# A change to a kernel

A Trainium2 kernel in Tile. Each change is traced through the code before it is run; then its result is given, and at the end why.

## The inputs

From the reference program:

~~~python
D_MODEL = 4096
BATCH = 1
SEQ = 256
DEPTH = 1
MIX_WIDTH = D_MODEL
CONV_WIDTH_CH = MIX_WIDTH // 2
ATTN_HEADS = 16
HEAD_DIM = 128
ATTN_WIDTH = ATTN_HEADS * HEAD_DIM
CONV_KERNEL = 31
DILATED_PATTERNS = ((128, 1), (512, 4), (2048, 16))
ATTN_BLOCK = 128
REL_BUCKETS = 32
REL_MAX_DISTANCE = 1024
NORM_EPS = 1e-6
LN_EPS = 1e-5
NEG_INF = -1e30
IN_SPLITS = (CONV_WIDTH_CH, CONV_WIDTH_CH, CONV_WIDTH_CH,
             ATTN_WIDTH, ATTN_WIDTH, ATTN_WIDTH, ATTN_WIDTH)
IN_WIDTH = sum(IN_SPLITS)
kernel_name = "hybrid_conformer_conv_dilated_window_attn_encoder"
_drawn_inputs = setup_inputs
def setup_inputs(seed: int = 0) -> dict:
    key = jax.random.key(seed)
    ks = jax.random.split(key, 12)
    f32 = jnp.float32
    x = jax.random.normal(ks[0], (BATCH, SEQ, D_MODEL), f32)
    norm_g = 1.0 + 0.02 * jax.random.normal(ks[1], (DEPTH, D_MODEL), f32)
    w_in = jax.random.normal(ks[2], (DEPTH, D_MODEL, IN_WIDTH), f32) * D_MODEL ** -0.5
    q_norm_g = 1.0 + 0.02 * jax.random.normal(ks[3], (DEPTH, HEAD_DIM), f32)
    k_norm_g = 1.0 + 0.02 * jax.random.normal(ks[4], (DEPTH, HEAD_DIM), f32)
    rel_bias = 0.5 * jax.random.normal(ks[5], (REL_BUCKETS, ATTN_HEADS), f32)
    conv_w = jax.random.normal(ks[6], (DEPTH, CONV_KERNEL, CONV_WIDTH_CH), f32) * CONV_KERNEL ** -0.5
    conv_b = 0.02 * jax.random.normal(ks[7], (DEPTH, CONV_WIDTH_CH), f32)
    conv_ln_g = 1.0 + 0.02 * jax.random.normal(ks[8], (DEPTH, CONV_WIDTH_CH), f32)
    conv_ln_b = 0.02 * jax.random.normal(ks[9], (DEPTH, CONV_WIDTH_CH), f32)
    w_out = jax.random.normal(ks[10], (DEPTH, MIX_WIDTH, D_MODEL), f32) * MIX_WIDTH ** -0.5
    return {"x": x, "norm_g": norm_g, "w_in": w_in, "q_norm_g": q_norm_g, "k_norm_g": k_norm_g,
            "rel_bias": rel_bias, "conv_w": conv_w, "conv_b": conv_b, "conv_ln_g": conv_ln_g,
            "conv_ln_b": conv_ln_b, "w_out": w_out}
def setup_inputs(seed=0):
    import zlib
    import numpy as np
    out = dict(_drawn_inputs(seed))
    spreads = {}
    factors = {'norm_g': 7.086,
     'q_norm_g': 8.0,
     'k_norm_g': 8.0,
     'conv_b': 5.978,
     'conv_ln_g': 8.0,
     'conv_ln_b': 8.0}
    for name, (base, spread) in spreads.items():
        noise = np.random.default_rng([zlib.crc32(name.encode()), seed]).standard_normal(out[name].shape)
        drawn = base * np.exp(spread * noise) if base else spread * noise
        out[name] = __import__('jax').numpy.asarray(drawn.astype(out[name].dtype))
    for name, factor in factors.items():
        out[name] = (out[name] * factor).astype(out[name].dtype)
    return out
~~~

## The kernel

This version passes the check below.

~~~python
import math
from collections import deque
from contextlib import ExitStack
import numpy as np
import concourse.bass as bass
import concourse.tile as tile
from concourse import mybir
from concourse._compat import with_exitstack
F32 = mybir.dt.float32
F32R = mybir.dt.float32r
AF = mybir.ActivationFunctionType
ALU = mybir.AluOpType
AX = mybir.AxisListType
P = 128
S = 256
D = 4096
KT = D // P
NH = 16
DH = 128
CW = 2048
TAPS = 31
MID = TAPS // 2
NORM_EPS = 1e-6
LN_EPS = 1e-5
SCALE = DH ** -0.5
NEG = -1e30
RB = 32
NDEL = 2 * S
PRODUCT = 227
FILL, SAVED = ((0.95, 0.72), (0.96, 0.93)), (700, 700)
RAW = 3
LANDING = 8500
SETTLED = 3000
C4 = 16
XN_LOAD = {1 + (5 * c + 1) // 2: c for c in range(8)}
XN_SQUARE = {n + 5 + s: (c, s) for n, c in XN_LOAD.items() for s in range(2)}
EVAC_TABLE = {"conv": AF.Sigmoid, "agv": AF.Silu, "gate": AF.Silu}
C_VAL, C_GLU, C_GATE, C_Q, C_K, C_V, C_AG = (2048 * i for i in range(7))
GROUPS = [("conv", cb, C_GLU + 512 * cb, C_VAL + 512 * cb) for cb in range(4)]
GROUPS += [("gate", gp, C_GATE + 1024 * gp, C_GATE + 1024 * gp + 512) for gp in range(2)]
for _kind, _hg in zip("kkakakaa", (0, 1, 0, 2, 1, 3, 2, 3)):
    if _kind == "k":
        GROUPS.append(("qk", _hg, C_Q + 512 * _hg, C_K + 512 * _hg))
    else:
        GROUPS.append(("agv", _hg, C_AG + 512 * _hg, C_V + 512 * _hg))
N_IN = len(GROUPS)
GROUPS += [("out", og, 1024 * og, 1024 * og + 512) for og in range(4)]
FUSED_IN = range(2, 8)
FUSED = [(2, 4, 6, 8, 10) if g in FUSED_IN else () for g in range(N_IN)]
FUSED += [range(3)] + 3 * [range(7)]
ORDERS = N_IN * [range(16)]
ORDERS += [(3, 4, 5, 8, 9, 10, 11, 12, 13, 14, 15, 6, 0, 1, 2, 7)]
ORDERS += 3 * [(8, 9, 0, 10, 1, 11, 2, 3, 12, 4, 5, 13, 6, 14, 15, 7)]
W_SLOTS, W_MORE = 4, 4
VECS = {"conv_b": 0, "ln_g": 16, "ln_b": 32, "q_g": 48, "k_g": 49}
def _relative():
    bucket, pattern = np.zeros(NDEL, np.int64), np.zeros(NDEL, np.float32)
    half, exact, dmax = RB // 2, RB // 4, 1024
    for m in range(NDEL):
        d = S - m
        n = abs(d)
        if n < exact:
            b = n
        else:
            b = exact + int(
                np.float32(np.log(np.float32(n) / np.float32(exact)))
                / np.float32(math.log(dmax / exact))
                * np.float32(half - exact)
            )
            b = min(b, half - 1)
        b += half if d > 0 else 0
        bucket[m] = b
        c = int(n <= 64) + int(n % 4 == 0 and n <= 256) + int(n % 16 == 0 and n <= 1024)
        pattern[m] = math.log(c) if c else NEG
    return bucket, pattern
NONE, ONE, TWO = ((0, 0),), ((1, 0),), ((0, 2), (1, 0))
class Lane:
    def __init__(self, width, engines=(0, 1)):
        self.gens = deque()
        self.width = width
        self.engines = engines
    def add(self, gen):
        self.gens.append(gen)
    def step(self, left, spend):
        spent = 0
        for gen in list(self.gens)[: self.width]:
            if any(left[i] <= 0 for i in self.engines):
                break
            try:
                cost = next(gen) or 0
            except StopIteration:
                self.gens.remove(gen)
                continue
            cost = cost if isinstance(cost, tuple) else (cost, 0)
            spend(*cost)
            spent += sum(cost)
        return spent
@with_exitstack
def layer_kernel(
    ctx: ExitStack,
    tc: tile.TileContext,
    x,
    x_cols,
    w,
    vecs,
    conv_w,
    bias_rows,
    y,
):
    nc = tc.nc
    xs = x[0].rearrange("(s p) d -> p s d", p=P)
    state = {"side": "side", "taps": True}
    const = ctx.enter_context(tc.tile_pool(name="const", bufs=1))
    sb = ctx.enter_context(tc.tile_pool(name="sb", bufs=1))
    ps = ctx.enter_context(tc.tile_pool(name="ps", bufs=1, space=bass.MemoryType.PSUM))
    def t4(name):
        return sb.tile([P, 4, 256], F32, tag="c4", bufs=C4, name=name)
    def t2(name):
        return sb.tile([P, 512], F32, tag="t2", bufs=6, name=name)
    def h2(name):
        return t2(name).rearrange("p (a b) -> p a b", a=2)
    def side(name):
        return ps.tile([P, 512], F32, tag=state["side"], bufs=4, name=name)
    ones = const.tile([P, P], F32, name="ones")
    nc.vector.memset(ones, 1.0 / CW)
    def rsqrt(src, shape, mul, eps, name, wait=True):
        n = int(np.prod(shape[1:]))
        tag, bufs = ("rs_small", 6) if n <= 32 else ("rs_big", 5)
        v = sb.tile(shape, F32, tag=tag, bufs=bufs, name=name + "v")
        r = sb.tile(shape, F32, tag=tag, bufs=bufs, name=name + "r")
        t = sb.tile(shape, F32, tag=tag, bufs=bufs, name=name + "t")
        cost = 160 + n
        nc.vector.tensor_scalar(v, src, mul, eps, op0=ALU.mult, op1=ALU.add)
        yield cost
        if wait:
            yield from settled()
        nc.scalar.activation(r, v, AF.Sqrt)
        yield 0, 1400 + n
        if wait:
            yield from settled()
        nc.vector.reciprocal(r, r)
        nc.vector.tensor_mul(t, r, r)
        yield 3 * cost
        nc.vector.tensor_mul(t, t, v)
        nc.vector.tensor_scalar(t, t, -0.5, 1.5, op0=ALU.mult, op1=ALU.add)
        nc.vector.tensor_mul(r, r, t)
        yield 3 * cost
        return r
    warm = const.tile([P, 1], F32, name="warm")
    first_x = const.tile([P, KT + S], F32, name="first_x")
    g_cols = first_x[:, 0:KT]
    vec_cols = const.tile([P, 50], F32, name="vec_cols")
    def col(nm, i=0):
        return vec_cols[:, VECS[nm] + i : VECS[nm] + i + 1]
    n_pairs = KT // 2
    groups, n_in = GROUPS, N_IN
    NG = len(groups)
    left, now = [0, 0], [0]
    def spend(dve, act=0):
        left[0] -= dve
        left[1] -= act
    def landing():
        end = now[0] + LANDING
        while now[0] < end:
            yield
    def settled():
        end = now[0] + SETTLED
        while now[0] < end:
            yield
    def credit(ns):
        for i in range(2):
            left[i] += FILL[state["taps"]][i] * ns
        now[0] += ns
    raw_tiles = {}
    def load_pair(j, cuts=(0, 2048), between=None):
        g, jj = divmod(j, n_pairs)
        if g >= NG:
            return
        jj = ORDERS[g][jj]
        if groups[g][0] == "out":
            jj = (jj + n_pairs // 2) % n_pairs
        rt = sb.tile([P, 2048], F32, tag="raw", bufs=RAW, name=f"raw{j}")
        raw_tiles[j] = rt.rearrange("p (k c) -> p k c", k=2)
        for lo, hi in zip(cuts, cuts[1:]):
            nc.sync.dma_start(rt[:, lo:hi], w[g, jj, :, lo:hi])
            if between and hi == 1024:
                between()
    xh, xl, xnh, xnl, xsum = {}, {}, {}, {}, {}
    def new_split(k, nm):
        h = sb.tile([P, S], F32R, tag="xh", bufs=KT, name=f"{nm}h{k}")
        l = sb.tile([P, S], F32R, tag="xl", bufs=KT, name=f"{nm}l{k}")
        return h, l
    ss = const.tile([P, 2, 8], F32, name="ss")
    xT, x_chunks = {}, {}
    def load_xT(k0, n, queue):
        t = t4(f"xT{k0}")
        queue.dma_start(
            t[:, :n, :].rearrange("p a b -> p (a b)"),
            x_cols[:, KT + S * k0 : KT + S * (k0 + n)],
        )
        for i in range(n):
            xT[k0 + i] = t[:, i, :]
    def load_x(c):
        t = t4(f"x{c}").rearrange("p a b -> p (a b)").rearrange("p (s d) -> p s d", s=2)
        nc.sync.dma_start(t, xs[:, :, 512 * c : 512 * c + 512])
        x_chunks[c] = t
    def square_x(c, s):
        junk = t2(f"junk{c}_{s}")
        nc.scalar.activation(
            junk, x_chunks[c][:, s, :], AF.Square, accum_out=ss[:, s, c : c + 1]
        )
    def split_x(k):
        h, l = new_split(k, "x")
        src = xT.pop(k)
        nc.scalar.activation(h, src, AF.Copy, scale=g_cols[:, k : k + 1])
        nc.vector.scalar_tensor_tensor(
            l, src, g_cols[:, k : k + 1], h.bitcast(F32), op0=ALU.mult, op1=ALU.subtract
        )
        xh[k], xl[k] = h, l
        spend(480, 500)
    def split_xn(k):
        src = xT[k]
        nc.vector.scalar_tensor_tensor(
            src, src, g_cols[:, k : k + 1], state["rstd_row"], op0=ALU.mult, op1=ALU.mult
        )
        yield 480
        h, l = new_split(k, "n")
        nc.scalar.copy(h, src)
        yield 0, 400
        nc.vector.tensor_sub(l, src, h.bitcast(F32))
        xnh[k], xnl[k] = h, l
        yield 415
        if k % 2 and k // 2 in FUSED[FUSED_IN[0]]:
            yield from block_sums(k // 2, src_of=xT, parts=(xnh, xnl), out=xsum, name="xs")
    split_gens = deque()
    def split_more():
        for gen in list(split_gens)[:4]:
            cost = next(gen, None)
            if cost is None:
                split_gens.remove(gen)
            else:
                spend(*(cost if isinstance(cost, tuple) else (cost,)))
    def block_sums(j, src_of, parts, out, name):
        a11, a21, a12, a22 = (by_block(src_of[2 * j + k])[:, s] for k in range(2) for s in range(2))
        t = t2(f"{name}_{j}")
        s1, s2, s3, s4 = (
            t[:, P * i : P * i + P].rearrange("p (a i) -> p a i", a=4) for i in range(4)
        )
        nc.vector.tensor_sub(s1, a21, a22)
        nc.vector.tensor_sub(s2, s1, a11)
        yield 580
        nc.vector.tensor_sub(s3, a11, a21)
        nc.vector.tensor_add(s4, a12, s2)
        yield 580
        both = sb.tile([P, 2, 512], F32R, tag="c4", bufs=C4, name=f"{name}p{j}")
        nc.scalar.copy(both[:, 0], t)
        yield 0, 620
        nc.vector.tensor_sub(both[:, 1], t, both[:, 0].bitcast(F32))
        names = {
            f"s{i + 1}": [both[:, hl, P * i : P * i + P] for hl in range(2)] for i in range(4)
        }
        names["a11"] = [m[2 * j][:, :P] for m in parts]
        names["a12"] = [m[2 * j + 1][:, :P] for m in parts]
        names["a22"] = [m[2 * j + 1][:, P:] for m in parts]
        out[j] = names
        yield 690
    def by_block(ap):
        return ap.rearrange("p (s a i) -> p s a i", s=2, a=4) if len(ap.shape) == 2 else ap
    def finish_rstd():
        tot = const.tile([P, 2], F32, name="sstot")
        nc.vector.reduce_sum(tot, ss, axis=AX.X)
        r = yield from rsqrt(tot, [P, 2], 1.0 / D, NORM_EPS, "rx", wait=False)
        keep = const.tile([P, 2], F32, name="rstd")
        nc.vector.tensor_copy(keep, r)
        state["rstd"] = [keep[:, s : s + 1] for s in range(2)]
        flat = tc.dram_tile([2, P], F32, name="rstd_dram")
        for s in range(2):
            nc.sync.dma_start(flat[s, :].rearrange("(p o) -> p o", o=1), keep[:, s : s + 1])
        row = const.tile([P, S], F32, name="rstd_row")
        nc.sync.dma_start(
            row, bass.AP(tensor=flat.tensor, offset=flat.offset, ap=[[0, P], [1, S]])
        )
        state["rstd_row"] = row
    gqk = const.tile([P, 1], F32, name="gqk")
    wT = const.tile([P, 16, TAPS], F32, name="wT")
    bias_dram = tc.dram_tile([NH, NDEL], F32, name="bias_dram")
    def setup_gen():
        for _ in range(8):
            yield
        nc.sync.dma_start(vec_cols, vecs)
        nc.sync.dma_start(wT.rearrange("p a b -> p (a b)"), conv_w)
        for _ in range(4):
            yield
        nc.vector.tensor_mul(gqk, col("q_g"), col("k_g"))
        yield
        tb = t4("tb").rearrange("p a b -> p (a b)")[0:NH, :]
        nc.sync.dma_start(tb, bias_rows)
        for _ in range(4):
            yield
        nc.vector.tensor_add(tb[:, :NDEL], tb[:, :NDEL], tb[:, NDEL:])
        nc.sync.dma_start(bias_dram, tb[:, :NDEL])
        yield 600
    def twice(ap):
        return bass.AP(tensor=ap.tensor, offset=ap.offset, ap=[ap.ap[0], [0, 2], *ap.ap[1:]])
    aT, cT, mixA = {}, {}, {}
    conv_ready = {}
    def to_dram(srcs, n, name):
        ds = []
        for i, src in enumerate(srcs):
            ds.append(tc.dram_tile([P, 4 * n], F32, name=f"{name}d{i}"))
            nc.gpsimd.dma_start(ds[i], src)
        return ds
    def from_dram(ds, dsts, n):
        for d, dst in zip(ds, dsts):
            for b in range(4):
                nc.gpsimd.dma_start(
                    dst[32 * b : 32 * b + 32, :].rearrange("p (a n) -> p a n", a=4),
                    bass.AP(
                        tensor=d.tensor,
                        offset=d.offset + b * n,
                        ap=[[4 * n, 32], [P * n, 4], [1, n]],
                    ),
                )
    def through_dram(srcs, dsts, n, name):
        ds = to_dram(srcs, n, name)
        yield from landing()
        from_dram(ds, dsts, n)
        yield from landing()
    def flat(tile_):
        return tile_.rearrange("p a b -> p (a b)")
    def turn_blocks(tiles, name):
        out = []
        for i, tile_ in enumerate(tiles):
            tmp = flat(t4(f"{name}{i}"))
            view = tmp.rearrange("p (b t s i) -> p s t b i", b=4, t=4, s=2)
            for s in range(2):
                nc.vector.transpose(
                    view[:, s],
                    flat(tile_)[:, 512 * s : 512 * s + 512].rearrange(
                        "p (t b x) -> p t b x", t=4, b=4
                    ),
                )
                yield 700
            out.append(tmp)
        return out
    def turn_far(tiles, name):
        tmps = yield from turn_blocks(tiles, name)
        yield from through_dram(tmps, [flat(t) for t in tiles], 256, name)
    def near(far, name, **scale):
        t = t4(name)
        nc.scalar.activation(
            t.rearrange("p t (s a i) -> p (t s) a i", s=2, a=4),
            flat(far).rearrange("p (a t s i) -> p (t s) a i", a=4, t=4, s=2),
            AF.Copy, **scale,
        )
        return t
    def turned(tile_):
        v = flat(tile_).rearrange("p (a t s i) -> p t s a i", a=4, t=4, s=2)
        return [v[:, t] for t in range(4)]
    a_dram = {}
    def glu_post(cb, a):
        yield
        tmps = yield from turn_blocks([a], f"turn_a{cb}")
        a_dram[cb] = to_dram(tmps, 256, f"turn_a{cb}")
        yield from landing()
        conv_ready[cb] = True
    def fetch_gen(cb):
        while cb not in conv_ready:
            yield
        far = t4(f"far_a{cb}")
        from_dram(a_dram[cb], [flat(far)], 256)
        yield from landing()
        aT[cb] = near(far, f"a{cb}")
        yield 0, 1150
    taps, made = deque(), deque()
    cps = deque((const.tile([P, 4, S], F32, name=f"cp{i}"), 0) for i in range(2))
    def conv_range(k):
        return k - MID, max(0, MID - k), min(S, S + MID - k)
    def conv_products(cb):
        while cb not in cT:
            yield
        a = aT[cb]
        while taps and taps[-1][0] == cb:
            if not cps or cps[0][1] > now[0]:
                yield
                continue
            _, k = taps.pop()
            cp, _ = cps.popleft()
            sh, lo, hi = conv_range(k)
            for t in range(4):
                nc.scalar.activation(
                    cp[:, t, lo:hi], a[:, t, lo + sh : hi + sh], AF.Copy,
                    scale=wT[:, 4 * cb + t, k : k + 1],
                )
                if t == 3:
                    made.append((k, cp, now[0] + SETTLED))
                if t % 2:
                    yield 0, 1020
    def conv_gen(cb):
        while cb not in aT:
            yield
        a = aT[cb]
        c = t4(f"cT{cb}")
        for t in range(4):
            ch = 4 * cb + t
            nc.vector.tensor_scalar(
                c[:, t, :], a[:, t, :], wT[:, ch, MID : MID + 1], col("conv_b", ch),
                op0=ALU.mult, op1=ALU.add,
            )
            yield 410
        cT[cb] = c
        order = sorted((k for k in range(TAPS) if k != MID), key=lambda k: abs(k - MID))
        taps.extend((cb, k) for k in order)
        n_left = len(order)
        while n_left:
            if made and made[0][2] <= now[0]:
                k, cp, _ = made.popleft()
                _, lo, hi = conv_range(k)
                nc.vector.tensor_add(c[:, :, lo:hi], c[:, :, lo:hi], cp[:, :, lo:hi])
                cps.append((cp, now[0] + SETTLED))
                n_left -= 1
                yield 1225
            elif taps and left[0] > (0 if state["taps"] else 400):
                _, k = taps.popleft()
                sh, lo, hi = conv_range(k)
                n_left -= 1
                for t in range(4):
                    nc.vector.scalar_tensor_tensor(
                        c[:, t, lo:hi], a[:, t, lo + sh : hi + sh],
                        wT[:, 4 * cb + t, k : k + 1], c[:, t, lo:hi],
                        op0=ALU.mult, op1=ALU.add,
                    )
                    yield 470
            else:
                yield
            if n_left == 6 and cb < 3 and cb + 1 not in fetched:
                fetched.add(cb + 1)
                fetch_lane.add(fetch_gen(cb + 1))
        conv_done[cb] = True
    fetched = set()
    conv_done = {}
    def bcast4(ap):
        return bass.AP(tensor=ap.tensor, offset=ap.offset, ap=[ap.ap[0], [0, 4], [1, S]])
    def channel_mean(srcs, name, tot=None):
        tot = t4(name + "tot") if tot is None else tot
        for i, src in enumerate(srcs[1:]):
            nc.vector.tensor_add(tot, srcs[0] if i == 0 else tot, src)
            yield 1220
        flat = tot.rearrange("p a b -> p (a b)")
        for n in (512, 256):
            nc.vector.tensor_add(flat[:, :n], flat[:, :n], flat[:, n : 2 * n])
            yield 160 + n
        tot = flat[:, :S]
        yield
        yield
        while not state["side"]:
            yield
        pm = side(name + "pm")
        nc.tensor.matmul(pm[:, :S], ones, tot, start=True, stop=True)
        yield
        return pm
    ln_done = {}
    def ln_gen():
        while 3 not in conv_done:
            yield
        pm = yield from channel_mean([cT[cb] for cb in range(4)], "mu")
        mu = sb.tile([P, S], F32, tag="rs_big", bufs=5, name="mu")
        nc.scalar.copy(mu, pm[:, :S])
        yield 0, 400
        yield from settled()
        for cb in range(4):
            nc.vector.tensor_sub(cT[cb], cT[cb], bcast4(mu))
            yield 1220
        yield from settled()
        sq = [t4(f"sq{cb}") for cb in range(4)]
        for cb in range(4):
            while left[1] <= 0:
                yield
            nc.scalar.activation(sq[cb], cT[cb], AF.Square)
            yield 0, 1050
        yield from settled()
        pv = yield from channel_mean(sq, "va", sq[0])
        r = yield from rsqrt(pv[:, :S], [P, S], 1.0, LN_EPS, "rc")
        for cb in range(4):
            nc.vector.tensor_mul(cT[cb], cT[cb], bcast4(r))
            yield 1220
        yield from settled()
        for cb in range(4):
            for t in range(4):
                ch = 4 * cb + t
                while left[1] <= 0:
                    yield
                nc.scalar.activation(
                    cT[cb][:, t, :], cT[cb][:, t, :], AF.Silu,
                    bias=col("ln_b", ch), scale=col("ln_g", ch),
                )
                yield 0, 600
            ln_done[cb] = True
    mix_ready = {}
    g_dram = {}
    def gate_post(cb, g):
        yield
        tmps = yield from turn_blocks([g], f"turn_g{cb}")
        g_dram[cb] = to_dram(tmps, 256, f"turn_g{cb}")
    def gated_gen():
        while 3 not in conv_done:
            yield
        for cb in range(4):
            g = t4(f"far_g{cb}")
            from_dram(g_dram[cb], [flat(g)], 256)
            yield from landing()
            while cb not in ln_done:
                yield
            for t in range(4):
                c = by_block(cT[cb][:, t, :])
                nc.vector.tensor_mul(c, c, turned(g)[t])
                mix_ready[NH + 4 * cb + t] = c
                yield 415
    def ag_post(hg, ag):
        yield
        yield from turn_far([ag], f"turn_ag{hg}")
        mixA[hg] = ag
    vt, qt, kt = {}, {}, {}
    qk_ready = {}
    def qk_norm(hg):
        st = sb.tile([P, 16], F32, tag="rs_small", bufs=6, name=f"ssqk{hg}")
        both = (qt[hg], kt[hg])
        for i, src in enumerate(both):
            v = src.rearrange("p a b -> p (a b)")
            for n in range(8):
                junk = sb.tile([P, DH], F32, tag="junk", bufs=1, name=f"sq{hg}_{i}_{n}")
                nc.scalar.activation(
                    junk, v[:, DH * n : DH * n + DH], AF.Square,
                    accum_out=st[:, 8 * i + n : 8 * i + n + 1],
                )
                if n % 4 == 3:
                    yield 0, 1960
        yield from settled()
        r = yield from rsqrt(st, [P, 16], 1.0 / DH, NORM_EPS, f"rqk{hg}")
        yield from settled()
        for i, src in enumerate(both):
            v = src.rearrange("p a b -> p (a b)")
            for n in range(8):
                w_ = v[:, DH * n : DH * n + DH]
                nc.scalar.activation(
                    w_, w_, AF.Copy, scale=r[:, 8 * i + n : 8 * i + n + 1]
                )
                if n % 4 == 3:
                    yield 0, 1600
        yield from settled()
        yield from turn_far([qt[hg], kt[hg]], f"turn_qk{hg}")
        qt[hg] = near(qt[hg], f"near_q{hg}", scale=gqk)
        yield 0, 1150
        qk_ready[hg] = True
    def head_gen(hg, hh):
        h = 4 * hg + hh
        hs = slice(DH * hh, DH * hh + DH)
        while hg not in qk_ready:
            yield
        T = sb.tile([P, 384], F32, tag="toep", bufs=4, name=f"T{h}")
        nc.sync.dma_start(
            T,
            bass.AP(
                tensor=bias_dram.tensor,
                offset=bias_dram.offset + h * NDEL + 1,
                ap=[[1, P], [1, 384]],
            ),
        )
        yield from landing()
        while not state["side"]:
            yield
        psc = side(f"psc{h}").rearrange("p (i j) -> p i j", i=2)
        for it in range(2):
            nc.tensor.matmul(
                psc[:, it, :], qt[hg][:, hh, P * it : P * it + P], turned(kt[hg])[hh],
                start=True, stop=True,
            )
        yield
        pr = t2(f"pr{h}")
        pi = pr.rearrange("p (i j) -> p i j", i=2)
        window = bass.AP(
            tensor=T.tensor, offset=T.offset + S - 1, ap=[T.ap[0], [P, 2], [-1, 256]]
        )
        nc.vector.scalar_tensor_tensor(pi, psc, SCALE, window, op0=ALU.mult, op1=ALU.add)
        nm = sb.tile([P, 2], F32, tag="st", bufs=8, name=f"nm{h}")
        z = sb.tile([P, 2], F32, tag="st", bufs=8, name=f"z{h}")
        nc.vector.reduce_max(nm, pi, axis=AX.X, negate=True)
        yield 1370
        yield from settled()
        for it in range(2):
            nc.scalar.activation(
                pi[:, it, :], pi[:, it, :], AF.Exp,
                bias=nm[:, it : it + 1], accum_out=z[:, it : it + 1],
            )
        yield 0, 1380
        yield from settled()
        nc.vector.reciprocal(z, z)
        yield 160
        yield from settled()
        for it in range(2):
            nc.scalar.activation(
                pi[:, it, :], pi[:, it, :], AF.Copy, scale=z[:, it : it + 1]
            )
        yield 0, 1000
        yield from settled()
        tmp = t2(f"turn_p{h}")
        nc.vector.transpose(
            tmp.rearrange("p (b c i) -> p c b i", b=4, c=4),
            pr.rearrange("p (c b x) -> p c b x", c=4, b=4),
        )
        yield 700
        yield from through_dram([tmp], [pr], 128, f"turn_p{h}")
        pT = pr.rearrange("p (a i j x) -> p j i a x", a=4, i=2, j=2)
        while hg not in mixA or not state["side"]:
            yield
        po = side(f"po{h}")
        for jt in range(2):
            nc.tensor.matmul(
                po[:, :S], vt[hg][:, jt, hs], pT[:, jt], start=jt == 0, stop=jt == 1
            )
        yield
        m = turned(mixA[hg])[hh]
        nc.vector.tensor_mul(m, m, by_block(po[:, :S]))
        mix_ready[h] = m
        yield 415
    mh, ml = {}, {}
    progress = {"in": -1}
    mx = {}
    def mix_split_gen():
        waiting, later, done = list(ORDERS[N_IN]), [], 0
        while waiting or later:
            ready = [j for j in waiting if 2 * j in mix_ready and 2 * j + 1 in mix_ready]
            if not ready or progress["in"] < done + 3:
                if later:
                    j = later.pop(0)
                    yield from block_sums(j, src_of=mix_ready, parts=(mh, ml), out=mx, name="ms")
                else:
                    yield
                continue
            j = ready[0]
            waiting.remove(j)
            done += 2
            pair = [(kk, *new_split(kk, "m")) for kk in (2 * j, 2 * j + 1)]
            for kk, h, l in pair:
                nc.scalar.copy(by_block(h), mix_ready[kk])
            yield 0, 800
            for kk, h, l in pair:
                nc.vector.tensor_sub(by_block(l), mix_ready[kk], by_block(h).bitcast(F32))
                mh[kk], ml[kk] = h, l
            yield 830
            if j in FUSED[N_IN]:
                yield from block_sums(j, src_of=mix_ready, parts=(mh, ml), out=mx, name="ms")
            elif j in FUSED[-1]:
                later.append(j)
    post_lane, head_lane, gate_lane, mix_lane = Lane(2), Lane(4), Lane(1, ()), Lane(1)
    fetch_lane, ag_lane = Lane(1, (1,)), Lane(1, ())
    conv_lane, ln_lane, cp_lane = Lane(1, (0,)), Lane(1, (0,)), Lane(1, (1,))
    post_lane.add(setup_gen())
    fetch_lane.add(fetch_gen(0))
    for cb in range(4):
        conv_lane.add(conv_gen(cb))
        cp_lane.add(conv_products(cb))
    ln_lane.add(ln_gen())
    gate_lane.add(gated_gen())
    mix_lane.add(mix_split_gen())
    def pump(more=0):
        credit(more)
        if left[0] > 0:
            split_more()
        for lane in (gate_lane, fetch_lane, ag_lane, ln_lane, ln_lane, post_lane, head_lane, post_lane, mix_lane, mix_lane):
            lane.step(left, spend)
        for _ in range(0 if split_gens else 8):
            if not conv_lane.step(left, spend):
                break
        if left[1] > 1500 and not split_gens:
            cp_lane.step(left, spend)
        for i in range(2):
            left[i] = min(left[i], SAVED[i])
    def more_rows():
        if split_gens:
            split_more()
        else:
            pump(PRODUCT)
    def busy():
        return head_lane.gens or gate_lane.gens
    xr_tiles = {}
    def add_out(g, e, s, acc, queues=(nc.sync,)):
        c, n = groups[g][2 + e], 512 // len(queues)
        for i, queue in enumerate(queues):
            t = xr_tiles[(g, e)][:, s, n * i : n * i + n]
            nc.vector.tensor_add(t, t, acc[:, n * i : n * i + n])
            spend(690 // len(queues))
            queue.dma_start(y[0][P * s : P * s + P, c + n * i : c + n * i + n], t)
    def half_tile(g, e):
        kind, idx = groups[g][:2]
        tile_ = t4(f"{kind}{idx}_{e}")
        flat = tile_.rearrange("p a b -> p (a b)")
        return tile_, flat.rearrange("p (s c) -> p s c", s=2)
    def evacuate(g, e, accs):
        rstd = state["rstd"]
        if e == 1:
            pair, tile_ = state["sig"]
        else:
            tile_, pair = half_tile(g, e)
            state["sig"] = pair, tile_
        for s in range(2):
            t = pair[:, s, :]
            if e == 0:
                nc.scalar.activation(t, accs[s], AF.Sigmoid, scale=rstd[s])
            else:
                nc.vector.scalar_tensor_tensor(t, accs[s], rstd[s], t, op0=ALU.mult, op1=ALU.mult)
                spend(745)
        spend(0, 690)
        post(g, e, tile_, pair)
    def evacuate_sum(g, e, s, acc):
        kind = groups[g][0]
        fn = EVAC_TABLE.get(kind, AF.Copy) if e == 0 or kind == "gate" else AF.Copy
        fused = (g, e) in more_tiles
        if not fused and s == 0 and (g, e) != (1, 1):
            plain_tiles[(g, e)] = half_tile(g, e)
        tile_, pair = (more_tiles if fused else plain_tiles).get((g, e)) or plain_tiles[(g, 0)]
        t = pair[:, s, :]
        if fused:
            nc.vector.tensor_add(t, t, acc)
            spend(690)
            if fn != AF.Copy:
                nc.scalar.activation(t, t, fn)
                spend(0, 620)
        elif g == 1 and e == 1:
            tile_, first = plain_tiles[(g, 0)]
            t = first[:, s, :]
            nc.vector.scalar_tensor_tensor(
                t, acc, state["rstd"][s], t, op0=ALU.mult, op1=ALU.mult
            )
            spend(745)
        else:
            scale = state["rstd"][s] if g == 1 else 1.0
            nc.scalar.activation(t, acc, fn, scale=scale)
            spend(0, 620)
        if fused and kind == "conv" and e == 1:
            tile_, first = more_tiles[(g, 0)]
            nc.vector.tensor_mul(first[:, s, :], first[:, s, :], t)
            spend(690)
        if s == 1:
            post(g, e, tile_, pair)
    plain_tiles = {}
    def post(g, e, tile_, pair):
        kind, idx = groups[g][:2]
        if kind == "conv" and e == 1:
            post_lane.add(glu_post(idx, tile_))
        elif kind == "gate":
            post_lane.add(gate_post(2 * idx + e, tile_))
        elif kind == "agv" and e == 0:
            ag_lane.add(ag_post(idx, tile_))
        elif kind == "agv":
            vt[idx] = pair
        elif kind == "qk" and e == 0:
            qt[idx] = tile_
        elif kind == "qk":
            kt[idx] = tile_
            post_lane.add(qk_norm(idx))
            for hh in range(4):
                head_lane.add(head_gen(idx, hh))
    more_tiles = {}
    accs = {}
    def products(n, e, part):
        g, k = divmod(n, KT)
        if k == 0 and part == 0:
            accs[(g, e)] = [
                ps.tile([P, 512], F32, tag="acc", bufs=4, name=f"acc{g}_{e}_{s}") for s in range(2)
            ]
        h, l = xh[k], xl[k]
        key = divmod(n, 2)
        wp = stream.parts[key][part][:, 512 * e : 512 * e + 512]
        for s in range(2):
            a = accs[(g, e)][s]
            hs, ls = h[:, P * s : P * s + P], l[:, P * s : P * s + P]
            if part == 0:
                nc.tensor.matmul(a, hs, wp, start=k == 0, stop=False)
                nc.tensor.matmul(a, ls, wp, start=False, stop=False)
            else:
                nc.tensor.matmul(a, hs, wp, start=False, stop=k == KT - 1)
        credit(PRODUCT * (4 - 2 * part))
        if part == 1:
            if k == KT - 1:
                evacuate(g, e, accs.pop((g, e)))
            if e == 1:
                del stream.parts[key]
                stream.free(key)
    class Stream:
        def __init__(self):
            self.held = {"ws": 0, "c4": 0}
            self.tags = {}
            self.more = 0
            self.parts = {}
            self.todo, self.parts_left = deque(), {}
            for u in range(NG * n_pairs):
                g, slot = divmod(u, n_pairs)
                make = self.split_plain if g else self.split_one
                if ORDERS[g][slot] in FUSED[g]:
                    make = self.split_fused
                new = [(n, f, u) for n, f in make(u)]
                self.parts_left[u] = len(new)
                self.todo.extend(new)
        def room(self, n, more):
            held = self.held
            return held["ws"] + n <= W_SLOTS and held["c4"] + more <= self.more
        def tile(self, name, of, tag):
            self.held[tag] += 1
            self.tags.setdefault(of, []).append(tag)
            bufs, n = (W_SLOTS, 2048) if tag == "ws" else (C4, 1024)
            return sb.tile([P, n], F32R, tag=tag, bufs=bufs, name=name)
        def two(self, name, of):
            if self.room(0, 2):
                return [self.tile(f"{name}{i}", of, "c4") for i in range(2)]
            t = self.tile(name, of, "ws")
            return t[:, :1024], t[:, 1024:]
        def free(self, of):
            for tag in self.tags.pop(of):
                self.held[tag] -= 1
        def step(self):
            if not self.todo or not any(self.room(*need) for need in self.todo[0][0]):
                return False
            _, f, u = self.todo.popleft()
            f()
            self.parts_left[u] -= 1
            if not self.parts_left[u]:
                del raw_tiles[u]
                load_pair(u + RAW)
            return True
        def split_one(self, u):
            def part(k):
                src = raw_tiles[u][:, k]
                h, l = self.two(f"wh{u}_{k}", (u, k))
                nc.scalar.copy(h, src)
                nc.vector.tensor_sub(l, src, h.bitcast(F32))
                spend(1225, 1055)
                self.parts[(u, k)] = (h, l)
            def first():
                src = raw_tiles[0][:, 0]
                h, l = self.two("wh0_0", (0, 0))
                a, b = slice(0, 512), slice(512, 1024)
                nc.vector.tensor_copy(h[:, a], src[:, a])
                split_x(0)
                nc.scalar.copy(h[:, b], src[:, b])
                for c in (a, b):
                    nc.vector.tensor_sub(l[:, c], src[:, c], h[:, c].bitcast(F32))
                self.parts[(0, 0)] = (h, l)
            return [(TWO, first if u + k == 0 else lambda k=k: part(k)) for k in range(2)]
        def split_plain(self, u):
            def first():
                self.parts[(u, "h")] = self.tile(f"wh{u}", (u, "h"), "ws")
                high(0)
            def high(k):
                h = self.parts[(u, "h")][:, 1024 * k : 1024 * k + 1024]
                nc.scalar.copy(h, raw_tiles[u][:, k])
                spend(0, 1055)
            def low():
                h, l = self.parts[(u, "h")], self.tile(f"wl{u}", (u, "l"), "ws")
                src = raw_tiles[u].rearrange("p k c -> p (k c)")
                nc.vector.tensor_sub(l, src, h.bitcast(F32))
                spend(2290)
                self.parts[(u, "l")] = l
            return [(ONE, first), (NONE, lambda: high(1)), (ONE, low)]
        def split_fused(self, u):
            def blocks():
                return raw_tiles[u].rearrange("p k (e c) -> p (k e) c", e=2)
            def both(name, src, names):
                hl = self.two(f"{name}_{u}", (u, name))
                h, l = (t.rearrange("p (a c) -> p a c", a=2) for t in hl)
                nc.scalar.copy(h, src)
                nc.vector.tensor_sub(l, src, h.bitcast(F32))
                spend(1225, 1055)
                for i, nm in enumerate(names):
                    self.parts[(u, nm)] = (h[:, i, :], l[:, i, :])
            def one():
                r = blocks()
                both("b", r[:, 0:2, :], ("b11", "b21"))
                nc.vector.tensor_add(r[:, 0:4:3, :], r[:, 0:3:2, :], twice(r[:, 3, :]))
                spend(1225)
            def two():
                r = blocks()
                t = self.tile(f"b22_{u}", (u, "b22"), "c4" if self.room(0, 1) else "ws")
                h, l = t[:, 0:512], t[:, 512:1024]
                nc.scalar.copy(h, r[:, 2, :])
                nc.vector.tensor_sub(l, r[:, 2, :], h.bitcast(F32))
                nc.vector.tensor_add(r[:, 2, :], r[:, 0, :], r[:, 2, :])
                nc.vector.tensor_add(r[:, 1, :], r[:, 2, :], r[:, 1, :])
                spend(2050, 620)
                self.parts[(u, "b22")] = (h, l)
            def three():
                both("t13", blocks()[:, 0:4:3, :], ("t1", "t3"))
            def four():
                both("t42", blocks()[:, 1:3, :], ("t4", "t2"))
            return [(TWO, one), (((0, 1), (1, 0)), two), (TWO, three), (TWO, four)]
        def bank(self, g, name, tag):
            return ps.tile([P, 512], F32, tag=tag, bufs=4, name=f"{name}_{g}")
        def triple(self, acc, a, b, start, stop):
            nc.tensor.matmul(acc, a[0], b[0], start=start, stop=False)
            nc.tensor.matmul(acc, a[1], b[0], start=False, stop=False)
            nc.tensor.matmul(acc, a[0], b[1], start=False, stop=stop)
            credit(3 * PRODUCT)
        def before(self):
            while self.step():
                pass
        def group(self, g):
            last_group, into = g == NG - 1, groups[g][0] == "out"
            tags = ("side", "acc") if g % 2 else ("acc", "side")
            rows, sums = ((mh, ml), mx) if into else ((xnh, xnl), xsum)
            if g == 1:
                rows = xh, xl
            one = {n: self.bank(g, n, tags[0]) for n in ("c11", "c21", "c12", "c22")}
            more = None
            fused_left = n_fused = len(FUSED[g])
            firsts = [s for s, j in enumerate(ORDERS[g]) if j in FUSED[g]]
            window = range(1, (firsts + [n_pairs - 1])[0])
            for slot, j in enumerate(ORDERS[g]):
                u = g * n_pairs + slot
                state["side"] = tags[1] if slot in window and len(window) > 4 else None
                state["taps"] = not firsts
                if g == n_in - 1:
                    progress["in"] = 2 * slot
                self.more = W_MORE if firsts and slot + 2 >= firsts[0] else 0
                if g == 1 and slot % 2 == 0 and slot < n_pairs - 2:
                    load_xT(2 * slot + 4, 4, nc.sync)
                if slot == 7 and into:
                    for e in range(2):
                        c = groups[g][2 + e]
                        t = t4(f"xr{g}_{e}").rearrange("p a b -> p (a b)")
                        t = t.rearrange("p (s c) -> p s c", s=2)
                        nc.sync.dma_start(t, xs[:, :, c : c + 512])
                        xr_tiles[(g, e)] = t
                if slot == 14 and not into and groups[g][0] in EVAC_TABLE:
                    nc.scalar.activation(warm, ones[:, 0:1], EVAC_TABLE[groups[g][0]])
                if j in FUSED[g]:
                    if more is None:
                        while into and (j not in mx or busy()):
                            state["side"] = tags[1]
                            pump(PRODUCT)
                        state["side"] = None
                        more = {n: self.bank(g, n, tags[1]) for n in ("m1", "m5", "m6", "m7")}
                    first, last = fused_left == n_fused, fused_left == 1
                    while j not in sums:
                        more_rows()
                    self.fused(u, sums[j], one, more, first, last)
                    fused_left -= 1
                    if last:
                        self.add_more(g, more)
                    continue
                for k in (2 * j, 2 * j + 1):
                    while k not in rows[0]:
                        more_rows()
                if slot < n_pairs - 1:
                    self.plain(u, j, rows, one, slot == 0)
                    if g == 1:
                        split_gens.extend(split_xn(k) for k in (2 * j, 2 * j + 1))
                    continue
                for e in range(2):
                    for s in range(2):
                        self.before()
                        self.plain_last(u, j, rows, s, e, one)
                        acc = one[f"c{s + 1}{e + 1}"]
                        if into:
                            end = last_group and (s, e) == (1, 1)
                            add_out(g, e, s, acc, (nc.scalar, nc.sync) if end else (nc.sync,))
                        else:
                            evacuate_sum(g, e, s, acc)
                    if not into:
                        pump()
                for part in "hl":
                    del self.parts[(u, part)]
                    self.free((u, part))
                if g == 1:
                    split_gens.extend(split_xn(k) for k in (2 * j, 2 * j + 1))
        def fused(self, u, a, one, more, first, last):
            order = (
                (more["m1"], "a11", "b11", ""), (one["c11"], "a12", "b21", "b"),
                (one["c12"], "s4", "b22", "b22"),
                (more["m5"], "s1", "t1", ""), (more["m7"], "s3", "t3", "t13"),
                (more["m6"], "s2", "t2", ""), (one["c21"], "a22", "t4", "t42"),
            )
            for i, (acc, an, bn, freed) in enumerate(order):
                self.before()
                own = acc in more.values()
                self.triple(acc, a[an], self.parts.pop((u, bn)), own and first, own and last)
                if freed:
                    self.free((u, freed))
        def blocks_of(self, u, j, rows, part):
            w = self.parts[(u, part)]
            for k in range(2):
                a = [rows[i][2 * j + k] for i in range(2)]
                yield (
                    [[t[:, P * s : P * s + P] for t in a] for s in range(2)],
                    [w[:, 1024 * k + 512 * e : 1024 * k + 512 * e + 512] for e in range(2)],
                )
        def plain(self, u, j, rows, one, first):
            for part in "hl":
                for e in range(2):
                    self.before()
                    for k, (a, b) in enumerate(self.blocks_of(u, j, rows, part)):
                        for s in range(2):
                            acc = one[f"c{s + 1}{e + 1}"]
                            begin = first and part == "h" and k == 0
                            nc.tensor.matmul(acc, a[s][0], b[e], start=begin, stop=False)
                            if part == "h":
                                nc.tensor.matmul(acc, a[s][1], b[e], start=False, stop=False)
                    credit((8 if part == "h" else 4) * PRODUCT)
                    if part == "h":
                        pump()
                del self.parts[(u, part)]
                self.free((u, part))
            pump()
        def plain_last(self, u, j, rows, s, e, one):
            acc = one[f"c{s + 1}{e + 1}"]
            for part in "hl":
                for k, (a, b) in enumerate(self.blocks_of(u, j, rows, part)):
                    end = part == "l" and k == 1
                    nc.tensor.matmul(acc, a[s][0], b[e], start=False, stop=end)
                    if part == "h":
                        nc.tensor.matmul(acc, a[s][1], b[e], start=False, stop=False)
            credit(6 * PRODUCT)
        def add_more(self, g, more):
            u = t2(f"us{g}")
            if groups[g][0] != "out":
                for e in range(2):
                    more_tiles[(g, e)] = half_tile(g, e)
                r = [[more_tiles[(g, e)][1][:, s, :] for e in range(2)] for s in range(2)]
                nc.scalar.copy(r[0][0], more["m1"])
                nc.vector.tensor_add(u, r[0][0], more["m6"])
                nc.vector.tensor_add(r[1][0], u, more["m7"])
                nc.vector.tensor_sub(r[0][1], more["m5"], u)
                nc.vector.tensor_sub(r[1][1], more["m5"], r[1][0])
                spend(2750, 570)
                return
            r = [[xr_tiles[(g, e)][:, s, :] for e in range(2)] for s in range(2)]
            m1, v = t2(f"m1s{g}"), t2(f"vs{g}")
            nc.scalar.copy(m1, more["m1"])
            nc.vector.tensor_add(r[0][1], r[0][1], more["m5"])
            nc.vector.tensor_add(r[1][1], r[1][1], more["m5"])
            nc.vector.tensor_add(u, m1, more["m6"])
            nc.vector.tensor_add(v, u, more["m7"])
            nc.vector.tensor_add(r[0][0], r[0][0], m1)
            nc.vector.tensor_sub(r[0][1], r[0][1], u)
            nc.vector.tensor_add(r[1][0], r[1][0], v)
            nc.vector.tensor_sub(r[1][1], r[1][1], v)
            spend(5500, 570)
    stream = Stream()
    nc.scalar.dma_start(first_x, x_cols[:, 0 : KT + S])
    xT[0] = first_x[:, KT:]
    load_pair(0, (0, 512, 1024, 2048), between=lambda: load_xT(1, 1, nc.sync))
    load_xT(2, 2, nc.sync)
    load_pair(1, (0, 1024, 2048))
    load_xT(4, 4, nc.sync)
    load_pair(2)
    load_xT(8, 4, nc.sync)
    nc.scalar.copy(warm, ones[:, 0:1])
    spin = side("spin")
    for _ in range(11):
        nc.tensor.matmul(spin[:, :P], ones, ones, start=True, stop=True)
    stream.step()
    split_x(1)
    stream.step()
    rstd_steps = None
    for g in range(n_in):
        if g > 0:
            stream.group(g)
            continue
        for k in range(KT):
            n = g * KT + k
            if n == 0:
                for part in range(2):
                    for e in range(2):
                        products(n, e, part)
                for m in (2, 3):
                    split_x(m)
                    stream.step()
                rstd_steps = finish_rstd()
            else:
                products(n, 0, 0)
                if k == KT - 1:
                    products(n, 0, 1)
                if k > 0 and n > 1:
                    products(n - 1, 1, 0)
                    products(n - 1, 1, 1)
                if n + 3 < KT:
                    split_x(n + 3)
                stream.step()
                if k < KT - 1:
                    products(n, 0, 1)
                else:
                    products(n, 1, 0)
                    products(n, 1, 1)
            if n % 4 == 0 and 12 + n < KT:
                load_xT(12 + n, 4, nc.sync)
            if n == KT - 4:
                load_xT(0, 4, nc.sync)
            if n in XN_LOAD:
                load_x(XN_LOAD[n])
            if n in XN_SQUARE:
                square_x(*XN_SQUARE[n])
            if k == KT - 3 and groups[g][0] in EVAC_TABLE:
                nc.scalar.activation(warm, ones[:, 0:1], EVAC_TABLE[groups[g][0]])
            if 26 <= n <= 28:
                next(rstd_steps)
            elif n == 29:
                list(rstd_steps)
            pump()
    progress["in"] = KT + 2
    mix_lane.engines = ()
    for g in range(n_in, NG):
        stream.group(g)
def _layout(i):
    def cols(a):
        return a.reshape(-1, P).T
    w_in, w_out = i["w_in"][0], i["w_out"][0]
    n_pairs = KT // 2
    bucket, pattern = _relative()
    w = np.empty((len(GROUPS), n_pairs, P, 2, 2, 512), np.float32)
    for g, (kind, _, *firsts) in enumerate(GROUPS):
        src = w_out if kind == "out" else w_in
        for e, c in enumerate(firsts):
            part = src[:, c : c + 512].reshape(n_pairs, 2, P, 512)
            w[g, :, :, :, e] = part.transpose(0, 2, 1, 3)
        for j in FUSED[g]:
            jj = (j + n_pairs // 2) % n_pairs if kind == "out" else j
            b = w[g, jj].reshape(P, 4, 512)
            w[g, jj] = b[:, (0, 2, 3, 1)].reshape(P, 2, 2, 512)
    x_cols = i["x"][0].T.reshape(KT, P, S).transpose(1, 0, 2).reshape(P, KT * S)
    vecs = [i[n][0] for n in ("conv_b", "conv_ln_g", "conv_ln_b", "q_norm_g", "k_norm_g")]
    return {
        "x": i["x"],
        "x_cols": np.concatenate([cols(i["norm_g"][0]), x_cols], axis=1),
        "w": w.reshape(len(GROUPS), n_pairs, P, 2048),
        "vecs": np.concatenate([cols(v) for v in vecs], axis=1),
        "conv_w": i["conv_w"][0].T.reshape(16, P, TAPS).transpose(1, 0, 2).reshape(P, -1),
        "bias_rows": np.concatenate(
            [i["rel_bias"].T[:, bucket], np.tile(pattern, (NH, 1))], axis=1
        ),
    }
_OUT = ((1, S, D), "float32")
def kernel(**inputs):
    import concourse.bacc as _bacc
    from concourse.bass_utils import run_bass_kernel_spmd as _run
    nc = _bacc.Bacc("TRN2", target_bir_lowering=False, num_devices=1, dynamic_dma_scratch_size=2048)
    arrays, args = {}, []
    feed = _layout({name: np.asarray(a) for name, a in inputs.items()})
    for name, a in feed.items():
        a = np.ascontiguousarray(a)
        arrays[f"in_{name}_dram"] = a
        args.append(
            nc.dram_tensor(
                f"in_{name}_dram", a.shape, mybir.dt.from_np(a.dtype), kind="ExternalInput"
            ).ap()
        )
    args.append(
        nc.dram_tensor(
            "out_dram", _OUT[0], mybir.dt.from_np(np.dtype(_OUT[1])), kind="ExternalOutput"
        ).ap()
    )
    with tile.TileContext(nc) as tc, tc.manual_schedule():
        layer_kernel(tc, *args)
    r = _run(nc, [arrays], core_ids=[0])
    return r.results[0]["out_dram"]
~~~

## The check

Each version is built for the chip and then run in the instruction-level simulator with its race detector on. The run must end, and the outputs must be finite and agree with the reference within bounds. A version can fail by a data race, a semaphore race, a deadlock, NaN or inf, wrong values, a read of memory that it has not written, or a refusal by the build. The simulator fills memory that was never written with NaN and refuses most reads of bytes that still belong to an earlier tile. Tile gives a tile its slot at its first write; tiles of one tag take their slots in the order in which the code first writes them, while other ready work may be reordered; a deadlock over slots is found when the kernel is built.

## Change 1, to the kernel above

~~~diff
--- before.py
+++ after.py
@@ -45,11 +45,11 @@
         GROUPS.append(("agv", _hg, C_AG + 512 * _hg, C_V + 512 * _hg))
 N_IN = len(GROUPS)
 GROUPS += [("out", og, 1024 * og, 1024 * og + 512) for og in range(4)]
-FUSED_IN = range(2, 8)
+FUSED_IN = range(2, 9)
 FUSED = [(2, 4, 6, 8, 10) if g in FUSED_IN else () for g in range(N_IN)]
-FUSED += [range(3)] + 3 * [range(7)]
+FUSED += [range(4)] + 3 * [range(7)]
 ORDERS = N_IN * [range(16)]
-ORDERS += [(3, 4, 5, 8, 9, 10, 11, 12, 13, 14, 15, 6, 0, 1, 2, 7)]
+ORDERS += [(4, 5, 8, 9, 10, 11, 12, 13, 0, 14, 1, 15, 2, 6, 3, 7)]
 ORDERS += 3 * [(8, 9, 0, 10, 1, 11, 2, 3, 12, 4, 5, 13, 6, 14, 15, 7)]
 W_SLOTS, W_MORE = 4, 4
 VECS = {"conv_b": 0, "ln_g": 16, "ln_b": 32, "q_g": 48, "k_g": 49}
~~~

### Trace

1. Hunks.
- `FUSED_IN = range(2, 9)`: group 8 becomes fused. It touches the `xsum` lifetimes (tag c4), the four extra PSUM banks, the `W_MORE` tiles, the side-bank window and `_layout`.
- `FUSED += [range(4)]`: pair 3 of group 14 becomes fused.
- `ORDERS[14]`: pairs 0,1,2,3 now stand in slots 8,10,12,14, and slot 0 is pair 4.

2. Which group is 8? There are four conv (0-3) and two gate (4,5); then "kkakakaa" gives 6=k0, 7=k1, 8=a0, 9=k2, 10=a1, 11=k3, 12=a2, 13=a3. Group 8 is `agv` with hg 0. In `evacuate_sum` it takes the `fused` branch: e=0 adds and applies Silu, e=1 adds only. `post` sets `vt[0] = pair` and starts `ag_post`. `add_more` builds both tiles with `half_tile`, so shapes agree.

3. Do the weights match the new algebra? `_layout` permutes blocks `for j in FUSED[g]`, with the rotation by 8 for "out". `load_pair` reads `ORDERS[g][jj]` with the same rotation. Group 14 still has each of 0..15 once: 4,5,8-13,0,14,1,15,2,6,3,7. The values follow both tables.

4. Does pair 3 have sums? `if j in FUSED[N_IN]` runs `block_sums` for 0..3; `elif j in FUSED[-1]` queues 4,5,6. All seven of `mx` exist for groups 15-17.

5. Accumulation flags in group 14: slot 0 is plain with `begin` on the first matmul of each bank, and slot 15 (pair 7) is plain with `stop`. The m-banks start at slot 8 and stop at slot 14 through `fused_left`. Each group has its own bank, so the clearing of a bank's written bits that the Trainium skill's PSUM page describes reaches no neighbour.

6. Can the loops that wait in Python run for ever? Slot 0 of group 14 has `state["side"]` None and needs heads 8,9. Their `mixA[2]` comes from group 12, and group 13 has window 1..14, about 80 us long, so their `po` matmuls fit. Slots 1..7 have side banks for the mean matmuls, and slot 8 pumps until `busy()` is false with the side restored. Slot 9 and on need only finished rows. This looks closed by time, not by a guard.

7. Window of group 8: firsts[0]=2 gives `range(1, 2)`, length 1, so side is None throughout. Thus `qt[0]`, `kt[0]` stay in c4 all through group 8, together with `qt[1]`, `kt[1]`.

8. Count c4 (16 slots), which no general guard limits; only the stream checks `held["c4"] + more <= self.more`. In group 7, slots 3-4, in the passing code: block sums 4 left only if that is their last group, as pair 2's is spent; weights up to 4; `qt0`, `kt0` 2; `turn_blocks` temporaries 2; `aT` 1; `cT` of the started conv blocks. Spare Vector time up to there is roughly 90 us against some 45 us per conv block, so about 3 `cT`. That sums to about 16.

9. The same point in group 8 after the change: `xsum` is still live, since group 8 is now its last reader (4 after slot 2); weights 4, because `self.more` is 4 from slot 0; `qt0`, `kt0`, `qt1`, `kt1` 4; temporaries for `turn_qk1` 2; `aT` 1; `cT` 2 or 3. The sum is 17 or 18. In the old group 8 the first two items were zero. `near` also needs its new tile before the old `qt` is finished.

10. What would such a tile wait for? The temporaries' `nc.vector.transpose` stands in the Vector stream ahead of the `nc.vector.tensor_sub` splits that the fused matmuls need, and these matmuls release the weights and sums. `kt0` waits for `psc` in group 9, still later. So a 17th tile closes a cycle. Step 8's conv progress is an estimate, so the overflow is likely, not certain.

11. A second narrow place: group 14, slots 6-7. Slot 7 loads two `xr` tiles and `self.more` is 4 from slot 6, formerly 10. Up to 7 `mx` tiles, `cT3`, a `far_g` and `mixA[3]` with `vt[3]` can be live: about 17 again. Formerly first fused slot 12 left the weights out until the norm had drained.

12. SBUF bytes do not grow, and no new operand kinds appear. Data paths, layout and PSUM close; the c4 slots do not. Forecast: with `xsum` kept one group more while heads lose their side banks, the build meets a slot deadlock. The alternative is a pass if conv progress is slower than estimated.

Verdict before the run: it deadlocks (chance of passing: 38 in 100).

### Result

The version deadlocked.

~~~text
DeadlockException: Deadlock detected!
Tile c12_10_6598 (needed by I-6615, InstMatmult from kernel.py::1004) is waiting for a slot of tag 'acc' of pool 'ps' (bufs=4); all of that tag's slots are held by c11_10_6596, c21_10_6597, psc2_6515, psc3_6518.
Tile wh162_6632 (needed by I-6633, InstTensorCopy from kernel.py::856) is waiting for a slot of tag 'ws' of pool 'sb' (bufs=4); all of that tag's slots are held by wh160_6524, wh161_6600, wl160_6545, wl161_6603.
Tile raw165_6647 (needed by I-6648, InstDMACopy from kernel.py::185) is waiting for a slot of tag 'raw' of pool 'sb' (bufs=3); all of that tag's slots are held by raw162_6489, raw163_6547, raw164_6605.
If the tiles on a line above must be live at the same time, raise bufs= for their tag or give some of them another tag.
  line 1160, in kernel: with tile.TileContext(nc) as tc, tc.manual_schedule():
~~~

## Trying a fix

The message puts `c12_10` behind four `acc` slots: `c11_10`, `c21_10`, `psc2` and `psc3`. Group 9 is odd, so its side tiles use `acc`, the tag of group 10's banks. `head_gen` yields between the `psc` matmuls and their Vector read. Those matmuls cost nothing, so several heads can issue at once, but each read spends 1370 against `SAVED` 700. Likely heads 0 and 1 were read and the next group began first. The later reads stand behind Vector splits that need `wh162`; its `ws` slots need matmuls behind `c12_10`. `FUSED_IN = range(2, 9)` set this off by delaying the heads. A repair can trace each side tile's read before another group's banks. Reading at once does so without a drain; `po` and `pm` have the same slip.

~~~diff
--- before.py
+++ after.py
@@ -458,5 +458,4 @@
         pm = side(name + "pm")
         nc.tensor.matmul(pm[:, :S], ones, tot, start=True, stop=True)
-        yield
         return pm
     ln_done = {}
@@ -576,5 +575,4 @@
                 start=True, stop=True,
             )
-        yield
         pr = t2(f"pr{h}")
         pi = pr.rearrange("p (i j) -> p i j", i=2)
@@ -619,5 +617,4 @@
                 po[:, :S], vt[hg][:, jt, hs], pT[:, jt], start=jt == 0, stop=jt == 1
             )
-        yield
         m = turned(mixA[hg])[hh]
         nc.vector.tensor_mul(m, m, by_block(po[:, :S]))
~~~

Each side tile now has its last reader traced in the step that writes it, so no later bank can wait for an untraced read. The price is that a head's 1370 is spent at once: heads 2 and 3 may wait for group 10's window and keep `qt0` and `kt0` in c4 longer. Group 10 takes no extra weight tiles and `xsum` is dead there, which favours it. Group 14, with up to seven `mx` entries and the `xr` tiles, remains the main risk. Chance of passing: 62 in 100.

The patched version passed the check.

The pass confirms that reading side tiles in the writing step cures the fault for the check, with the whole change kept; the patched version was not run on a chip. Other lane work no longer sits between write and read. The `po` and `pm` hunks were not tested alone. That later reads "stand behind Vector splits" is likely, not shown. "Each side tile" is too wide: `spin` has no reader.

## Why change 1 failed

When all of a tag's slots are held, another may be asked for only when the last use of at least one of the tiles holding them does not stand behind the work that waits for it. The swapped tags in `group` require this of scratch tiles at every handover. Before the change, group 8 had the window 1 to 14, where heads that were ready could issue and read their scores early. That was pacing, not a guard; fusing it left `state["side"]` at None there.

On a chip. The build stops while the instructions are being ordered, so no program exists and nothing reaches a chip.

The trace in hindsight. The forecast was right, but its cause was wrong: steps 9 and 10 blame c4. Step 10 had the heads in the right group, "`kt0` waits for `psc` in group 9", but did not follow psc into tag `acc`.

Step 12, "Data paths, layout and PSUM close; the c4 slots do not", has it the wrong way round: PSUM is what failed, and the message names no c4 tile. Whether a 17th tile would close a cycle, as step 10 says, was not tested. The patched version keeps group 8 fused and passes, so the count of 17 or 18 in step 9, which rested on estimated conv progress, closed no cycle there.

Step 11's second place, and step 6's loops in group 14, also stand in the patched version and did no harm there.

To carry over. When a group is fused and so loses its side window, find where its delayed scratch tiles move, and check that their readers do not stand behind work that waits for the next group's banks in the swapped PSUM tag.
